# A change to a kernel

A Trainium2 kernel in raw Bass. Each change is traced through the code before it is run; then its result is given, and at the end why.

## The inputs

From the reference program:

~~~python
D_MODEL = 1024
BATCH = 1
SEQ = 256
DEPTH = 2
HEAD_DIM = 64
LRU_WIDTH = D_MODEL // 2
LRU_BLOCKS = LRU_WIDTH // HEAD_DIM
SB_HEADS = D_MODEL // 256
FOX_HEADS = D_MODEL // 256
SB_WIDTH = SB_HEADS * HEAD_DIM
FOX_WIDTH = FOX_HEADS * HEAD_DIM
D_MIX = LRU_WIDTH + SB_WIDTH + FOX_WIDTH
CONV_WIDTH = 4
LRU_C = 8.0
D_FF = 2816
Q_BLOCK = 128
N_SUB = 3
EPS = 1e-6
SPLIT_SIZES = (LRU_WIDTH, LRU_WIDTH,
               SB_WIDTH, SB_WIDTH, SB_WIDTH,
               FOX_WIDTH, FOX_WIDTH, FOX_WIDTH,
               FOX_HEADS)
N_IN = sum(SPLIT_SIZES)
SPLIT_POINTS = tuple(int(v) for v in np.cumsum(SPLIT_SIZES)[:-1])
CHUNK = 64
NEG_INF = -1e30
N_MIXERS = 4
GROUP_W = D_MODEL // N_MIXERS
D_MIX_2 = N_MIXERS * GROUP_W
POOL_WINDOWS = (2, 4, 8, 16)
N_POOL_GROUPS = len(POOL_WINDOWS)
POOL_GROUP = GROUP_W // N_POOL_GROUPS
CA_HEADS = GROUP_W // HEAD_DIM
CA_LEFT_CHUNKS = 8
CA_MAX_REL = 256
CA_REL_SIZE = CHUNK + CA_MAX_REL
SA_HEADS = GROUP_W // HEAD_DIM
def setup_inputs(seed=0):
    out = dict(first_inputs(seed))
    for name, value in second_inputs(seed + 1).items():
        if name != "x":
            out[name + "_2"] = value
    return out
def setup_inputs(seed=0):
    import zlib
    import numpy as np
    out = dict(_drawn_inputs(seed))
    spreads = {}
    factors = {'b_rgate': 8.0,
     'b_igate': 8.0,
     'g_mix_2': 3.311,
     'pool_scale_2': 4.66,
     'ca_rel_2': 2.877,
     'mla_g_cq_2': 8.0,
     'mla_g_ckv_2': 7.61,
     'g_group_2': 4.321,
     'g_ffn_2': 4.576}
    for name, (base, spread) in spreads.items():
        noise = np.random.default_rng([zlib.crc32(name.encode()), seed]).standard_normal(out[name].shape)
        drawn = base * np.exp(spread * noise) if base else spread * noise
        out[name] = jnp.asarray(drawn.astype(out[name].dtype))
    for name, factor in factors.items():
        out[name] = (out[name] * factor).astype(out[name].dtype)
    return out
~~~

## The kernel

This version passes the check below. Parts that the changes do not touch are left out, as marked.

~~~python
from contextlib import ExitStack
import numpy as np
import concourse.bass as bass
from concourse import mybir
F32 = mybir.dt.float32
F32R = mybir.dt.float32r
ALU = mybir.AluOpType
ACT = mybir.ActivationFunctionType
AX = mybir.AxisListType
D = 1024
S = 256
KD = 8
# ... lines 13 to 22 left out
LNEXP = "natural_log_exp_and_others"
def columns(spec):
    at, out = 0, {}
    for name, n in spec:
        out[name] = at
        at += n
    return out, at
CONST_SPEC = [("ident", 128), ("ones", 128), ("eps", 1), ("one", 1), ("bd", 128), ("ntri", 128), ("partner", 96), ("rev", 128), ("cos", 256), ("sin", 256),
              ("cnt", 512), ("causal", 128), ("nones", 128), ("chunk", 256), ("sbpos", 128), ("sb01", 128),
              ("onehot", 320)]
CONST, NCONST = columns(CONST_SPEC)
FIRST = CONST["bd"]
VEC_SPEC = [("c", 8), ("c2", 8), ("gfinal", 8), ("t5", 4)]
for _l in range(2):
    VEC_SPEC += [(f"bada{_l}", 72), (f"gnorm{_l}", 24), (f"convw{_l}", 16), (f"convb{_l}", 4), (f"br{_l}", 4),
                 (f"bi{_l}", 4), (f"lam{_l}", 4), (f"gmix{_l}", 8), (f"gqk{_l}", 2), (f"bf{_l}", 1),
                 (f"bmod{_l}", 48), (f"g2mix{_l}", 8), (f"gcq{_l}", 2), (f"gckv{_l}", 1),
                 (f"ggroup{_l}", 8), (f"gffn{_l}", 8), (f"wf{_l}", 32)]
VEC, NVEC = columns(VEC_SPEC)
SUBS = [("ffn", 0, 0), ("mix1", 0, 1), ("ffn", 0, 2), ("ffn", 1, 0), ("mix1", 1, 1), ("ffn", 1, 2),
        ("mix2", 0, 0), ("ffn", 0, 1), ("mix2", 1, 0), ("ffn", 1, 1)]
NSUB = len(SUBS)
NTICK = {"ffn": 33, "mix1": 14, "mix2": 14}
FIRST_ADA = 8
ADA_N = (21, 3, 20, 20, 3, 20, 3, 20, 2, 0)
NADA = 120
FFN_AT = {n: j for j, n in enumerate(n for n in range(NSUB) if SUBS[n][0] == "ffn")}
ATT0 = {1: 0, 4: 2, 6: 4, 8: 10}
# ... lines 51 to 60 stand in the diff
    if SUBS[n][0] == "ffn":
        at = [q for q in halves if q * NTICK["ffn"] // len(halves) == t]
    else:
        at = [q for q in halves if ADA_AT[SUBS[n][0]][q // 2] == t]
    return [(first + q // 2, q % 2) for q in at]
def build(nc, A):
    ctx = ExitStack()
    with ctx:
        def sb(name, shape, dtype=F32):
            return ctx.enter_context(nc.sbuf_tensor(name, shape, dtype))
        def sem(name):
            return ctx.enter_context(nc.semaphore(name))
        PS = ctx.enter_context(nc.psum_tensor("PS", [128, 8, 512], F32))
        ring = sb("ring", [128, NSLOT, SLOT])
        X = sb("X", [128, KD, S])
        HH = sb("HH", [128, KD, S], F32R)
        HL = sb("HL", [128, KD, S], F32R)
        WH = sb("WH", [128, NSPLIT, HALF], F32R)
        WL = sb("WL", [128, NSPLIT, HALF], F32R)
        WFH = sb("WFH", [128, 2, 32], F32R)
        WFL = sb("WFL", [128, 2, 32], F32R)
        SQ = sb("SQ", [128, KD, S])
        CN = sb("CN", [128, NCONST])
        VC = sb("VC", [128, NVEC])
        MOD = sb("MOD", [128, 240])
        AB = sb("AB", [128, 96])
        SM_ = sb("SMALL", [128, 160])
        R = sb("R", [128, S])
# ... lines 89 to 98 left out
        s_hi, s_lo, s_half = sem("s_hi"), sem("s_lo"), sem("s_half")
# ... lines 100 to 107 left out
        s_proj = sem("s_proj")
# ... lines 109 to 123 left out
        s_o, s_oss, s_od, s_ot, s_oh, s_ol = (sem("s_" + k) for k in ("o", "oss", "od", "ot", "oh", "ol"))
        s_op2, s_xp = sem("s_op2"), sem("s_xp")
# ... lines 126 to 140 left out
        for n, (kind, l, j) in enumerate(SUBS):
            UNIT0.append(len(units))
            if kind == "mix1":
                units += [(A[f"win{l}"][i], HALF) for i in range(8)] + [(A[f"winv{l}"][i], HALF) for i in range(2)]
                units += [(A[f"wout{l}"][i], HALF) for i in range(4)]
            elif kind == "mix2":
# ... lines 147 to 153 left out
        loads = [("ada", i) for i in range(FIRST_ADA)] + [("unit", 0)]
        for n in range(NSUB):
            for t in range(NTICK[SUBS[n][0]]):
                if UNIT0[n] + t + 1 < len(units):
                    loads.append(("unit", UNIT0[n] + t + 1))
                loads += [("ada", i) for i, j in ada_halves(n, t) if j == 0]
        place = {load: p for p, load in enumerate(loads)}
        def ada_source(i):
            return (f"ada{i // 36}", i % 36) if i < 72 else (f"mod{(i - 72) // 24}", (i - 72) % 24)
# ... lines 163 to 238 left out
        OT = [SQ[:, 4 + i, :] for i in range(4)]
        OUT = SCR[:, 0:2048].rearrange("p (t d) -> p t d", t=2)
        stat = [SM_[:, 32 + 16 * i:48 + 16 * i] for i in range(4)]
        spl = SM_[:, 96:112]
        ca = SM_[:, 0:16]
        def ca_of(j):
            return SM_[:, j:j + 1]
        cb = SM_[:, 16:32]
        def softmax_of(t):
            return v3(P_SM[t], 4)
        def softmax2_of(a, t):
            n = 128 * (t + 1)
            return P2_SM[a % 2][:, 0:4 * n].rearrange("p (h k) -> p h k", h=4)
        def score_bank(n, b, t):
            w = 128 * (t + 1)
            return PS[:, b:b + t + 1, :].rearrange("p a s -> p (a s)").rearrange("p (h k) -> p h k", h=4)
        def depth_of(n):
            return NF if SUBS[n][0] == "ffn" else KD
        def down_half(n):
            return 2 * UNIT0[n + 1] - KD * depth_of(n) // 8
        def ends_in(n, u):
            kt = depth_of(n)
            return [c for c in range(KD) if (kt * c + kt - 1) // 16 == u]
        def summed(n, c):
            last = depth_of(n) * (c + 1) - 1
            if last % 8 == 7:
                return s_half, down_half(n) + last // 8 + 1
            return s_op, 6 * FFN_AT[n] + c + 1 - (c > 3)
# ... lines 267 to 276 stand in the diff
            return f"gmix{SUBS[n][1]}" if SUBS[n][0] == "mix1" else f"ggroup{SUBS[n][1]}"
        block = ctx.enter_context(nc.Block())
        @block.sync
        def _(e):
            e.dma_start(VC[:, :], A["vecs"]).then_inc(s_vec, 16)
            e.dma_start(CN[:, 0:FIRST], A["consts"][:, 0:FIRST]).then_inc(s_const, 16)
            e.dma_start(x_rows, A["x"].rearrange("(t p) d -> p t d", p=128)).then_inc(s_xload, 16)
            for p, (kind, i) in enumerate(loads):
                if p >= NSLOT:
                    was, j = loads[p - NSLOT]
                    if was == "ada":
                        e.wait_ge(s_mod, j + 1)
                    else:
                        e.wait_ge(s_lo, 2 * j + 2)
                if kind == "ada":
                    name, j = ada_source(i)
                    e.dma_start(ring[:, p % NSLOT, :], A[name][j]).then_inc(s_slot[p % NSLOT], 16)
                else:
                    source, n = units[i]
                    e.dma_start(ring[:, p % NSLOT, 0:2 * n], source).then_inc(s_slot[p % NSLOT], 16)
                if p == 14:
                    e.dma_start(CN[:, FIRST:], A["consts"][:, FIRST:]).then_inc(s_const_rest, 16)
            for t in range(2):
                for g in range(2):
                    e.wait_ge(s_proj, 40 + 2 * t + g + 1)
                    e.dma_start(A["out"][128 * t:128 * t + 128, 512 * g:512 * g + 512],
                                OUT[:, t, 512 * g:512 * g + 512]).then_inc(s_out, 16)
            e.wait_ge(s_out, 64)
        @block.gpsimd
        def _(e):
# ... lines 307 to 317 left out
            for n, (kind, l, _) in enumerate(SUBS):
                if kind == "mix1":
                    e.wait_ge(s_hl, 8 * n + 1)
                    e.dma_start(SW1[:, :], A[f"gates{l}"]).then_inc(s_gates, 16)
                if kind == "mix2":
# ... lines 323 to 346 left out
        def _(e):
# ... lines 348 to 374 left out
            def columns(n, u, b, freed, between=None):
                if freed:
                    e.wait_ge(s_proj, PROJ0[n] + freed)
                cols(2 * UNIT0[n] + 2 * u, n, PS[:, b, 0:256], u == 0)
                if between:
                    between()
                cols(2 * UNIT0[n] + 2 * u + 1, n, PS[:, b, 256:512], False)
            def tokens(n, u, b, freed, between):
                e.wait_ge(s_proj, PROJ0[n] + freed)
                for i in range(2):
                    h = 2 * UNIT0[n] + 2 * u + i
                    wh, wl = (v3(w, 4) for w in half_of(h))
                    e.wait_ge(s_hi, h + 1)
                    for t in range(2):
                        out, q = PS[:, b, 256 * t:256 * t + 256], slice(128 * t, 128 * t + 128)
                        for k in range(4):
                            mm(out, HH[:, 4 * i + k, q], wh[:, k, :], start=i == 0 and t == 0 and k == 0, stop=False, skip=True)
                            mm(out, HL[:, 4 * i + k, q], wh[:, k, :], start=False, stop=False, skip=True)
                    e.wait_ge(s_lo, h + 1)
                    for t in range(2):
                        out, q = PS[:, b, 256 * t:256 * t + 256], slice(128 * t, 128 * t + 128)
                        for k in range(4):
                            last = mm(out, HH[:, 4 * i + k, q], wl[:, k, :], start=False, stop=i == 1 and k == 3, skip=True)
                    last.then_inc(s_half, 1)
                    if i == 0:
                        between()
            def turned_out(n, o):
                e.wait_ge(s_od, o + 1)
                if o > OUT0[n]:
                    e.wait_ge(s_ol, o)
                for c in range(2):
# ... lines 406 to 412 stand in the diff
                    if r == 0 and c >= 2:
                        e.wait_ge(s_xp, m8 + c - 1)
                    if r == 1 and c in (2, 3):
                        e.wait_ge(s_xp, m8 + c + 5)
                    if r == 1 and c >= 4:
                        e.wait_ge(s_x, 8 * n + c - 3)
                    for j, k in enumerate(ks):
                        i = len(ks) * c + j
                        h = hr + i // 8
                        wh, wl = (v3(w, KD) for w in half_of(h))
                        if i % 8 == 0:
                            e.wait_ge(s_hi, h + 1)
                        if c == 0 and SUBS[n][0] == "mix1" and k < 4:
                            e.wait_ge(s_gnl, 4 * SUBS[n][1] + k + 1)
                        elif c == 0:
                            e.wait_ge(s_ol, tile_ready(n, k))
                        mm(out, wh[:, i % 8, :], YH[:, k, :], start=j == 0, stop=False)
                        mm(out, wh[:, i % 8, :], YL[:, k, :], start=False, stop=False)
                        if i % 8 == 0:
                            e.wait_ge(s_lo, h + 1)
                        last = mm(out, wl[:, i % 8, :], YH[:, k, :], start=False, stop=j == len(ks) - 1)
                        if i % 8 == 7:
                            last.then_inc(s_half, 1)
                        elif j == len(ks) - 1:
                            last.then_inc(s_op2, 1)
                    for step in between.get(c, ()):
                        step()
            def out_proj(n, xh, xl, ready):
                kt = depth_of(n)
                h0 = down_half(n)
# ... lines 443 to 474 left out
            def mixer1(n):
                l = SUBS[n][1]
                a0, r0, p0, o0 = ATT0[n], TR0[n], PROJ0[n], OUT0[n]
# ... lines 478 to 494 left out
                def head_sums():
                    e.wait_ge(s_fxsq, l + 1)
                    e.wait_ge(s_fabs, l + 1)
                    for k in range(4):
                        last = mm(PS[:, 6 + k // 2, 256 * (k % 2):256 * (k % 2) + 256], bd, v3(FSQ, 4)[:, k, :])
                    last.then_inc(s_fxss, 1)
# ... lines 501 to 510 left out
                def fox_turn(t):
                    e.wait_ge(s_aex, a0 + t + 1)
                    for kt in range(t + 1):
                        r = t + kt
                        if r == 1:
                            e.wait_ge(s_gnr, l + 1)
                        if r == 2:
                            e.wait_ge(s_apt, r0 + 1)
                        for h in range(4):
                            last = e.transpose(PS[:, 6 + r % 2, 128 * h:128 * h + 128], softmax_of(t)[:, h, 128 * kt:128 * kt + 128], ident)
                        last.then_inc(s_atr, 1)
                def fox_values():
                    e.wait_ge(s_apt, r0 + 3)
                    e.wait_ge(s_proj, p0 + 9)
# ... lines 525 to 530 left out
                def stick_scores(p):
                    e.wait_ge(s_aex, a0 + p + 1)
                    for h in (2 * p, 2 * p + 1):
                        z = PS[:, 2 + h, 0:384]
                        mm(z[:, 0:256], SBK[:, h, 0:128], SBQ[:, p, :], start=True, stop=False, skip=True)
                        last = mm(z[:, 256:384], SBK[:, h, 128:256], SBQ[:, p, 128:256], start=False, stop=False, skip=True)
                    last.then_inc(s_z, 1)
# ... lines 538 to 541 left out
                        mm(c, ntri, s_, start=False, stop=False, skip=True)
                        mm(c[:, 128:256], nones, s_[:, 256:384], start=False, stop=False, skip=True)
                        last = mm(v3(c, 3)[:, 0:3:2, :], ident,
                                  const("sbpos").rearrange("p (o k) -> p o k", o=1).to_broadcast([128, 2, 128]),
                                  start=False, stop=True, skip=True)
                    last.then_inc(s_cum, 1)
                def stick_values(t):
                    e.wait_ge(s_ze, 2 * l + 2)
                    e.wait_ge(s_proj, p0 + 10)
                    for h in range(4):
                        for kt in range(t + 1):
                            q = 128 * (t + kt)
                            last = mm(PS[:, 2 + t, 64 * h:64 * h + 64], SBL[h // 2][:, h % 2, q:q + 128], SBV[:, kt, 64 * h:64 * h + 64],
                                      start=kt == 0, stop=kt == t)
                    last.then_inc(s_spv, 1)
                def recurrence_sums():
                    e.wait_ge(s_gnsq, l + 1)
                    for k in range(4):
                        last = mm(PS[:, 7, 0:256], ones, GT[:, k, :], start=k == 0, stop=k == 3)
                    last.then_inc(s_gnss, 1)
                def beside_sbv():
                    fox_turn(1)
                    stick_scores(1)
                    stick_sums(0)
                columns(n, 0, 0, 0)
                columns(n, 1, 1, 0)
                columns(n, 2, 0, 1, lambda: (gate(0), gate(1)))
                columns(n, 3, 1, 2, lambda: (gate(2), gate(3)))
# ... lines 570 to 576 stand in the diff
                e.wait_ge(s_fsel, 32)
# ... lines 578 to 597 stand in the diff
                    sum_square(n + 1, c)
            def bias_of_distance():
                mm(PS[0:4, 0, 0:320], VC[0:32, VEC["t5"]:VEC["t5"] + 4], const("onehot", None, 32)).then_inc(s_t5mm, 1)
            def mixer2(n):
                l = SUBS[n][1]
                h0 = 2 * UNIT0[n]
                a0, r0, p0, o0 = ATT0[n], TR0[n], PROJ0[n], OUT0[n]
                def latent(u, b, freed):
                    e.wait_ge(s_proj, p0 + freed)
                    out = PS[:, b, 0:256]
                    for i in range(2):
                        h = h0 + 2 * u + i
                        wh, wl = (v3(w, 4) for w in half_of(h))
                        e.wait_ge(s_hi, h + 1)
                        for k in range(4):
                            mm(out, wh[:, k, :], HH[:, 4 * i + k, :], start=i == 0 and k == 0, stop=False)
                            mm(out, wh[:, k, :], HL[:, 4 * i + k, :], start=False, stop=False)
                        e.wait_ge(s_lo, h + 1)
                        for k in range(4):
                            last = mm(out, wl[:, k, :], HH[:, 4 * i + k, :], start=False, stop=i == 1 and k == 3)
                        last.then_inc(s_half, 1)
                def index_scores(t, g):
                    m = 128 * (t + 1)
                    per = 512 // m
                    u = 6 * l + (g if t == 0 else 2 + g)
                    if u >= 6 * l + 2:
                        e.wait_ge(s_relu, u - 1)
                    for j in range(per):
# ... lines 626 to 708 left out
                def attend(a, t, r, o, of):
                    e.wait_ge(s_apt, r)
                    if o > o0:
                        e.wait_ge(s_o, o)
# ... lines 713 to 717 left out
                def pooled(t, o):
                    e.wait_ge(s_poolw, 32 * (l + 1))
                    e.wait_ge(s_pmix, l + 1)
                    e.wait_ge(s_o, o)
# ... lines 722 to 730 left out
                columns(n, 0, 0, 0)
                columns(n, 1, 1, 0)
                columns(n, 2, 0, 1)
                columns(n, 3, 1, 2)
                e.wait_ge(s_proj, p0 + 3)
# ... lines 736 to 742 left out
                e.wait_ge(s_proj, p0 + 4)
# ... lines 744 to 748 left out
                columns(n, 5, 1, 4, beside_saq)
                latent_sums()
                columns(n, 6, 0, 5, lambda: (keys(), values_of_latent()))
# ... lines 752 to 764 left out
                def beside_cak():
                    pooled(1, o0 + 3)
                    turn(a0 + 2, 0, r0 + 3)
                    turned_out(n, o0 + 1)
                    attend(a0 + 2, 0, r0 + 4, o0 + 4, of_sa)
                    turned_out(n, o0 + 2)
                    sa_score(a0 + 3, 1)
                columns(n, 7, 1, 6, beside_caq)
                attend(a0, 0, r0 + 1, o0, of_mla)
                tokens(n, 8, 0, 7, beside_cav)
                attend(a0 + 1, 1, r0 + 3, o0 + 2, of_mla)
                turned_out(n, o0)
                columns(n, 9, 1, 8, beside_cak)
                turned_out(n, o0 + 3)
                turn(a0 + 3, 1, r0 + 4)
                turned_out(n, o0 + 4)
                e.wait_ge(s_toe_ca, 64 * (l + 1))
                e.wait_ge(s_proj, p0 + 10)
# ... lines 783 to 787 left out
                turned_out(n, o0 + 5)
                out_round(n, 0, {
                    1: (lambda: turned_out(n, o0 + 6),),
                    2: (lambda: turn(a0 + 5, 1, r0 + 7),),
                    4: (lambda: attend(a0 + 5, 1, r0 + 9, o0 + 7, of_ca),),
                    6: (lambda: turned_out(n, o0 + 7),),
# ... lines 794 to 812 left out
            for n, (kind, l, _) in enumerate(SUBS):
                if n == 1:
                    e.wait_ge(s_const_rest, 16)
                if kind == "mix1":
                    mixer1(n)
                elif kind == "mix2":
# ... lines 819 to 832 left out
        def _(e):
# ... lines 834 to 840 left out
            def hi(u):
                if u >= len(units):
                    return
                w = units[u][1]
                e.wait_ge(*landed(("unit", u)))
                for i in (2 * u, 2 * u + 1):
                    if i >= NSPLIT:
                        e.wait_ge(s_half, i - NSPLIT + 1)
                    e.activation(half_of(i)[0], slot_of(("unit", u))[:, w * (i % 2):w * (i % 2) + w], ACT.Copy).then_inc(s_hi, 1)
# ... lines 850 to 861 left out
            def down(n):
                for u in range(NTICK[SUBS[n][0]])[-depth_of(n) // 2:]:
                    hi(UNIT0[n] + u + 1)
                    for c in ends_in(n, u - (NTICK[SUBS[n][0]] - depth_of(n) // 2)):
                        e.wait_ge(s_x, 8 * n + c + 1)
                        square(n + 1, c)
            def ffn(n):
                j = FFN_AT[n]
                for f in range(NF):
                    hi(UNIT0[n] + f + 1)
# ... lines 872 to 883 left out
            def tile_scale(n, o):
                ss, rs = SM_[:, 112 + o % 2:113 + o % 2], SM_[:, 114 + o % 2:115 + o % 2]
                e.wait_ge(s_o, o + 1)
# ... lines 887 to 889 left out
            def tile_out(n, o):
                at, t = OTILES[SUBS[n][0]][o - OUT0[n]]
# ... lines 892 to 896 left out
            def mixer1(n):
                l = SUBS[n][1]
                u0, h0 = UNIT0[n], 2 * UNIT0[n]
                a0, r0, p0, o0 = ATT0[n], TR0[n], PROJ0[n], OUT0[n]
                def projected(u, out, b, scale=1.0):
                    e.wait_ge(s_half, h0 + 2 * u + 2)
                    e.activation(out, pair(b), ACT.Copy, scale=scale).then_inc(s_proj, 1)
# ... lines 904 to 910 left out
                def stick_logs(p):
                    z, l_ = PS[:, 2 + 2 * p:4 + 2 * p, 0:384], SBL[p]
                    e.wait_ge(s_z, 2 * l + p + 1)
                    step(e.activation(l_, z, ACT.Abs))
                    step(e.activation(l_, l_, ACT.Exp, scale=-1.0))
                    e.activation(l_, l_, ACT.Ln, bias=one, scale=1.0).then_inc(s_zl, 1)
# ... lines 917 to 930 left out
                hi(u0 + 1)
                e.wait_ge(s_zero1, 4)
                projected(0, LX[:, 0:2, 3:259], 0)
                hi(u0 + 2)
                projected(1, LX[:, 2:4, 3:259], 1)
                hi(u0 + 3)
                gate_out(0)
                gate_out(1)
                projected(2, LG[:, 0:2, :], 0)
                hi(u0 + 4)
                gate_out(2)
                gate_out(3)
                projected(3, LG[:, 2:4, :], 1)
                e.wait_ge(s_proj, p0 + 4)
                e.activation(GT, LG, ACT.Square).then_inc(s_gelusq, 1)
                hi(u0 + 5)
                e.wait_ge(s_sig, 4 * l + 4)
                e.wait_ge(s_prep, 1)
                for i in range(4):
                    c = 8 * l + i
                    e.activation(TT[:, i, :], G[:, i, 0, :], ACT.Tanh, scale=spl[:, c:c + 1])
                e.wait_ge(s_gelup, l + 1)
                e.activation(GT, GT, ACT.Sigmoid, scale=2.0 * GELU_C).then_inc(s_lrut, 1)
                projected(4, FXR[:, 0:2, :], 0)
                hi(u0 + 6)
                lnexp()
                for i in range(4):
                    c = 8 * l + i
                    last = e.activation(AA[:, i, :], G[:, i, 0, :], ACT.Exp, scale=spl[:, c + 4:c + 5])
                last.then_inc(s_lrue, 1)
                e.wait_ge(s_fabs, l + 1)
                step(e.activation(F1, F1, ACT.Exp, scale=-1.0))
                e.activation(F1, F1, ACT.Ln, bias=one[0:4, :], scale=1.0).then_inc(s_fln, 1)
# ... lines 964 to 973 stand in the diff
                step(e.activation(sq, ms, ACT.Ln, bias=eps, scale=1.0 / 64))
                e.activation(sq, sq, ACT.Exp, scale=-0.5).then_inc(s_fxr, 1)
                projected(6, SBQ, 0, 0.125)
                hi(u0 + 8)
                e.wait_ge(s_ylru, l + 1)
                e.activation(GT, LG, ACT.Square).then_inc(s_gnsq, 1)
                e.wait_ge(s_half, h0 + 16)
                spread(SBK, 1).then_inc(s_proj, 1)
# ... lines 982 to 994 stand in the diff
                for k in range(4):
                    e.wait_ge(s_gny, 4 * l + k + 1)
                    e.activation(YH[:, k, :], LG[:, k, :], ACT.Copy).then_inc(s_gnh, 1)
                stick_weights(0)
# ... lines 999 to 1012 stand in the diff
                for c in range(KD):
                    e.wait_ge(s_x, 8 * n + c + 1)
                    square(n + 1, c)
            def mixer2(n):
                l = SUBS[n][1]
                u0, h0 = UNIT0[n], 2 * UNIT0[n]
                a0, r0, p0, o0 = ATT0[n], TR0[n], PROJ0[n], OUT0[n]
                def landed_in(u):
                    e.wait_ge(s_half, h0 + 2 * u + 2)
                def projected(u, out, b, scale=1.0):
                    landed_in(u)
                    e.activation(out, pair(b), ACT.Copy, scale=scale).then_inc(s_proj, 1)
                def by_head(dst, b):
                    src = pair(b)
                    e.activation(dst[0:64, 0:4:2, :], src[0:64, :, :], ACT.Copy)
                    return e.activation(dst[0:64, 1:4:2, :], src[64:128, :, :], ACT.Copy)
                def positive(t, g):
                    m = 128 * (t + 1)
                    per = 512 // m
                    u = 6 * l + (g if t == 0 else 2 + g)
                    e.wait_ge(s_tk, u + 1)
                    rl = RL[t][:, 0:8 * m].rearrange("p (h k) -> p h k", h=8)
                    e.activation(rl[:, g * per:(g + 1) * per, :], v3(PS[:, 4 + u % 2, :], per), ACT.Relu).then_inc(s_relu, 1)
                def exponents2(a, t, scale, turns):
                    p3, s3, st = softmax2_of(a, t), score_bank(n, 2, t), stat[a % 2]
                    at = 4 if a < a0 + 2 else 0
                    e.wait_ge(s_amx, a + 1)
                    e.wait_ge(s_atr, turns)
                    for h in range(4):
# ... lines 1042 to 1049 left out
                hi(u0 + 1)
                projected(0, IQ[:, 0:2, :], 0)
                hi(u0 + 2)
                projected(1, IQ[:, 2:4, :], 1)
                hi(u0 + 3)
# ... lines 1055 to 1060 left out
                e.activation(SAK[64:128, 1, :], PS[0:64, 0, 0:256], ACT.Copy).then_inc(s_proj, 1)
                hi(u0 + 4)
# ... lines 1063 to 1066 left out
                e.activation(MSQ[:, 0:2, :], pair(1), ACT.Square).then_inc(s_proj, 1)
# ... lines 1068 to 1072 left out
                hi(u0 + 5)
                landed_in(4)
                e.activation(MSQ[:, 2, :], PS[:, 0, 0:256], ACT.Square).then_inc(s_msq, 1)
                e.activation(CKV, PS[:, 0, 0:256], ACT.Copy).then_inc(s_proj, 1)
# ... lines 1077 to 1080 left out
                hi(u0 + 6)
# ... lines 1082 to 1089 left out
                hi(u0 + 7)
# ... lines 1091 to 1095 left out
                hi(u0 + 8)
# ... lines 1097 to 1100 left out
                hi(u0 + 9)
# ... lines 1102 to 1107 left out
                hi(u0 + 10)
# ... lines 1109 to 1120 left out
                e.activation(CAK[64:128, 1:4:2, :], src[64:128, :, :], ACT.Copy).then_inc(s_proj, 1)
                hi(u0 + 11)
# ... lines 1123 to 1132 left out
                hi(u0 + 12)
# ... lines 1134 to 1137 left out
                hi(u0 + 13)
                tile_out(n, o0 + 7)
                hi(u0 + 14)
# ... lines 1141 to 1154 left out
            hi(0)
            for n, (kind, l, _) in enumerate(SUBS):
# ... lines 1157 to 1164 left out
                if kind == "mix1":
                    mixer1(n)
                elif kind == "mix2":
# ... lines 1168 to 1171 left out
            for t in range(2):
                for g in range(2):
                    e.wait_ge(s_xt, 8 + 2 * t + g + 1)
                    e.activation(OUT[:, t, 512 * g:512 * g + 512], PS[:, 2 * t + g, :], ACT.Copy).then_inc(s_proj, 1)
        @block.vector
        def _(e):
# ... lines 1178 to 1189 left out
            def lo(u):
                if u >= len(units):
                    return
                w = units[u][1]
                taken.append(("unit", u))
                for i in (2 * u, 2 * u + 1):
                    wh, wl = half_of(i)
                    e.wait_ge(s_hi, i + 1)
                    tt(wl, slot_of(("unit", u))[:, w * (i % 2):w * (i % 2) + w], wh.bitcast(F32), ALU.subtract).then_inc(s_lo, 1)
            def ada_half(i, j):
                if j == 0:
                    taken.append(("ada", i))
                    e.wait_ge(*landed(("ada", i)))
                bias = vec(f"bada{i // 36}", 2 * (i % 36) + j) if i < 72 else vec(f"bmod{(i - 72) // 24}", 2 * ((i - 72) % 24) + j)
                w = slot_of(("ada", i))[:, D * j:D * j + D]
# ... lines 1205 to 1208 left out
            def ada(n, t):
                for i, j in ada_halves(n, t):
                    ada_half(i, j)
# ... lines 1212 to 1226 left out
            def gates(n):
                gcol = MOD[:, 24 * n + 16:24 * n + 24]
                e.wait_ge(s_mod, 12 * n + 12)
                if n < 6 and SUBS[n][0] == "ffn":
                    step(ts(gcol, gcol, 1.0, 0.5, ALU.add, ALU.mult))
                elif n < 6:
                    step(ts(gcol, gcol, 1.0, None, ALU.add, None))
# ... lines 1234 to 1238 left out
            def down(n):
                kind = SUBS[n][0]
                gates(n)
                first = NTICK[kind] - depth_of(n) // 2
                for t in range(first, NTICK[kind]):
                    lo(UNIT0[n] + t + 1)
                    for c in ends_in(n, t - first):
                        residual(n, c)
                    ada(n, t)
            def ffn(n):
                j = FFN_AT[n]
                for f in range(NF):
                    lo(UNIT0[n] + f + 1)
# ... lines 1252 to 1255 left out
                    ada(n, f)
# ... lines 1257 to 1290 left out
            def tile_rest(n, o):
                at, t = OTILES[SUBS[n][0]][o - OUT0[n]]
                q = slice(128 * t, 128 * t + 128)
                e.wait_ge(s_oh, o + 1)
                for c in range(2):
                    last = stt(YL[:, at + c, q], PS[:, 7, 256 + 128 * c:384 + 128 * c], vec(gains_of(n), at + c),
                               YH[:, at + c, q].bitcast(F32), ALU.mult, ALU.subtract)
                last.then_inc(s_ol, 1)
            def partial(n, c):
                e.wait_ge(*summed2(n, 0, c))
                stt(X[:, c, :], out_bank2(0, c), MOD[:, 24 * n + 16 + c:24 * n + 17 + c], X[:, c, :], ALU.mult,
                    ALU.add).then_inc(s_xp, 1)
            def mixer1(n):
                l = SUBS[n][1]
                u0 = UNIT0[n]
                a0, r0, p0, o0 = ATT0[n], TR0[n], PROJ0[n], OUT0[n]
                cw, cbv = VEC[f"convw{l}"], VEC[f"convb{l}"]
                F0, F1 = FT[0:4, 0, :], FT[0:4, 1, :]
                def conv(i):
                    e.wait_ge(s_proj, p0 + i // 2 + 1)
# ... lines 1311 to 1327 left out
                def fox_tile(t):
# ... lines 1329 to 1332 left out
                    tt(v3(OT[t], 4), v3(PS[:, 6 + t, 0:256], 4),
                       st[:, 12:16].rearrange("p (h o) -> p h o", o=1).to_broadcast([128, 4, 64]), ALU.mult).then_inc(s_o, 1)
                def stick_tile(t):
                    e.wait_ge(s_spv, 2 * l + t + 1)
                    e.tensor_copy(OT[2 + t], PS[:, 2 + t, 0:256]).then_inc(s_o, 1)
                def stick_softplus(p):
                    s_ = SBS[p]
                    e.wait_ge(s_zl, 2 * l + p + 1)
                    step(stt(s_, PS[:, 2 + 2 * p:4 + 2 * p, 0:384], 0.0, SBL[p], ALU.max, ALU.add))
                    for h in range(2):
                        diag = v3(s_[:, h, :], 3)[:, 0:3:2, :]
                        last = tt(diag, diag, const("sb01").rearrange("p (o k) -> p o k", o=1).to_broadcast([128, 2, 128]), ALU.mult)
                    last.then_inc(s_zs, 1)
                lo(u0 + 1)
                ada(n, 0)
                lo(u0 + 2)
                conv(0)
                conv(1)
                lo(u0 + 3)
                conv(2)
                conv(3)
                lo(u0 + 4)
                ada(n, 3)
                e.wait_ge(s_gelusq, l + 1)
                step(ts(GT, GT, 0.044715, 1.0, ALU.mult, ALU.add))
                tt(GT, GT, LG, ALU.mult).then_inc(s_gelup, 1)
                lo(u0 + 5)
                e.wait_ge(s_sig, 4 * l + 4)
                tt(U, U, G[:, :, 1, :], ALU.mult)
                e.wait_ge(s_wf, l + 1)
                step(ts(F0, PS[0:4, 6, 0:256], VC[0:4, VEC[f"bf{l}"]:VEC[f"bf{l}"] + 1], None, ALU.add, None))
                stt(F1, F0, -1.0, F0, ALU.mult, ALU.max).then_inc(s_fabs, 1)
# ... lines 1365 to 1371 stand in the diff
                stt(TT, q, 1.0, TT, ALU.add, ALU.mult).then_inc(s_om, 1)
                e.wait_ge(s_fln, l + 1)
                step(stt(F0, F0, 0.0, F1, ALU.min, ALU.subtract))
                step(e.tensor_tensor_scan(F1, F0, F0, 0.0, ALU.add, ALU.bypass))
                e.wait_ge(s_zero1, 4)
                every = F1.rearrange("p (o s) -> p o s", o=1).to_broadcast([4, 4, 256])
                ts(FK[64:68, :, :], every, -1.0, None, ALU.mult, None)
                ts(FQ[96:100, :, :], every, 1.0, None, ALU.mult, None).then_inc(s_F, 1)
                e.wait_ge(s_mult, l + 1)
                step(tt(TT, TT, U, ALU.mult))
                for i in range(3):
                    e.tensor_tensor_scan(U[:, i, :], AA[:, i, :], TT[:, i, :], 0.0, ALU.mult, ALU.add)
                step(e.tensor_tensor_scan(U[:, 3, :], AA[:, 3, :], TT[:, 3, :], 0.0, ALU.mult, ALU.add))
                lo(u0 + 7)
                tt(LG, U, GT, ALU.mult).then_inc(s_ylru, 1)
                head_norms()
                lo(u0 + 8)
                maxima(0)
                maxima(1)
                lo(u0 + 9)
                e.wait_ge(s_gnr, l + 1)
# ... lines 1393 to 1398 stand in the diff
                    e.wait_ge(s_gnh, 4 * l + k + 1)
                    tt(YL[:, k, :], LG[:, k, :], YH[:, k, :].bitcast(F32), ALU.subtract).then_inc(s_gnl, 1)
                fox_tile(0)
                fox_tile(1)
                lo(u0 + 11)
                diagonal(n, o0)
# ... lines 1405 to 1425 stand in the diff
                    e.wait_ge(*summed2(n, 1, c))
                    stt(X[:, c, :], out_bank2(1, c), MOD[:, 24 * n + 16 + c:24 * n + 17 + c], X[:, c, :], ALU.mult,
                        ALU.add).then_inc(s_x, 1)
            def mixer2(n):
                l = SUBS[n][1]
                u0 = UNIT0[n]
                a0, r0, p0, o0 = ATT0[n], TR0[n], PROJ0[n], OUT0[n]
                rq = SM_[:, 118:120]
                def index_sum(t):
                    m = 128 * (t + 1)
                    rl = RL[t][:, 0:8 * m].rearrange("p (h k) -> p h k", h=8)
                    sc = SC[t][:, 0:m]
                    e.wait_ge(s_sav, l + 1)
                    for h in range(8):
                        e.wait_ge(s_relu, 6 * l + (h // 4 + 1 if t == 0 else 3 + h // 2))
                        ins = stt(sc, rl[:, h, :], IW[:, t, h:h + 1], chunk_of[t] if h == 0 else sc, ALU.mult, ALU.add)
                        if h < 7:
                            step(ins)
                    ins.then_inc(s_wsum, 1)
                def largest(t, rounds):
                    m = 128 * (t + 1)
                    m8 = stat[2 + t][:, 0:8]
                    for r in rounds:
                        src = SC[t][:, 0:m] if r == 0 else WK[t][:, 0:m]
                        if r == 0:
                            e.wait_ge(s_wsum, 2 * l + t + 1)
                        step(e.max(m8, src))
                        step(e.match_replace(WK[t][:, 0:m], m8, src, LOWEST))
# ... lines 1454 to 1458 left out
                def key_turn():
                    cos, sin = const("cos"), const("sin")
                    k1, k2 = ROT[64:96, 0:256], ROT[64:96, 256:512]
                    e.wait_ge(s_proj, p0 + 3)
# ... lines 1463 to 1492 left out
                def attended2(a, o):
# ... lines 1494 to 1498 left out
                    tt(v3(OT[o % 4], 4), v3(PS[:, 6, 0:256], 4),
                       st[:, 12:16].rearrange("p (h o) -> p h o", o=1).to_broadcast([128, 4, 64]), ALU.mult).then_inc(s_o, 1)
                def pooled(t, o):
                    e.wait_ge(s_poolmm, 2 * l + t + 1)
                    tile_free(o)
                    tt(OT[o % 4], PS[:, 6, 0:256], PSR, ALU.mult).then_inc(s_o, 1)
                def pool_sums(part):
                    cnt = v3(const("cnt"), 2)
                    if part == 0:
                        e.wait_ge(s_zero2, 9)
                        e.wait_ge(s_proj, p0 + 7)
# ... lines 1510 to 1523 left out
                lo(u0 + 1)
                ada(n, 0)
                lo(u0 + 2)
                ada(n, 1)
                lo(u0 + 3)
                ada(n, 2)
                lo(u0 + 4)
# ... lines 1531 to 1533 left out
                lo(u0 + 5)
# ... lines 1535 to 1537 left out
                lo(u0 + 6)
                latent_norm()
                largest(0, (3, 4, 5))
                lo(u0 + 7)
# ... lines 1542 to 1544 left out
                lo(u0 + 8)
# ... lines 1546 to 1551 left out
                lo(u0 + 9)
# ... lines 1553 to 1558 left out
                tile_rest(n, o0)
# ... lines 1560 to 1563 left out
                lo(u0 + 10)
                tile_rest(n, o0 + 1)
                diagonal(n, o0 + 3)
                attended2(a0 + 2, o0 + 4)
                tile_rest(n, o0 + 2)
                diagonal(n, o0 + 4)
                maxima2(a0 + 3, 1)
                tile_rest(n, o0 + 3)
                lo(u0 + 11)
                tile_rest(n, o0 + 4)
# ... lines 1574 to 1578 left out
                tile_rest(n, o0 + 5)
                diagonal(n, o0 + 6)
                gates(n)
                partial(n, 0)
                lo(u0 + 12)
                partial(n, 1)
                tile_rest(n, o0 + 6)
                partial(n, 2)
                partial(n, 3)
                attended2(a0 + 5, o0 + 7)
                partial(n, 4)
                diagonal(n, o0 + 7)
                partial(n, 5)
                lo(u0 + 13)
                partial(n, 6)
                tile_rest(n, o0 + 7)
                partial(n, 7)
                lo(u0 + 14)
                e.wait_ge(s_xp, 8 * MIX_AT[n] + 8)
# ... lines 1598 to 1613 left out
            lo(0)
            for n, (kind, l, _) in enumerate(SUBS):
# ... lines 1616 to 1618 left out
                if kind == "mix1":
                    mixer1(n)
                elif kind == "mix2":
# ... lines 1622 to 1671 left out
def lay_out(a):
# ... lines 1673 to 1691 left out
    for l in range(2):
# ... lines 1693 to 1709 left out
        out[f"ada{l}"] = turned(a["w_ada"][l])
# ... lines 1711 to 1722 left out
        out[f"wout{l}"] = np.concatenate([blocks(wo[list(ks)].reshape(-1, 1024)) for ks in ROUNDS["mix1"]])
# ... lines 1724 to 1728 left out
        out[f"gates{l}"] = np.ascontiguousarray(g.transpose(2, 0, 1, 3)).reshape(128, 1024)
# ... lines 1730 to 1755 left out
        out[f"wout2_{l}"] = np.concatenate([blocks(w[list(ks)].reshape(-1, 1024)) for ks in ROUNDS["mix2"]])
# ... lines 1757 to 1782 left out
~~~

## The check

Each version is built for the chip and then run in the instruction-level simulator with its race detector on. The run must end, and the outputs must be finite and agree with the reference within bounds. A version can fail by a data race, a semaphore race, a deadlock, NaN or inf, wrong values, a read of memory that it has not written, or a refusal by the build. The simulator fills memory that was never written with NaN and refuses most reads of bytes that still belong to an earlier tile.

## Change 1, to the kernel above

~~~diff
--- before.py
+++ after.py
@@ -51,10 +51,10 @@
 TR0 = {1: 0, 4: 3, 6: 6, 8: 15}
 MIX_AT = {1: 0, 4: 1, 6: 2, 8: 3}
 PROJ0 = {1: 0, 4: 10, 6: 20, 8: 30}
-ROUNDS = {"mix1": ((0, 1, 2, 3, 6, 7), (4, 5)), "mix2": ((6, 7, 0, 1, 4, 5), (2, 3))}
+ROUNDS = {"mix1": ((0, 1, 2, 3), (6, 7, 4, 5)), "mix2": ((6, 7, 0, 1, 4, 5), (2, 3))}
 OTILES = {"mix1": ((6, 0), (6, 1), (4, 0), (4, 1)), "mix2": ((6, 0), (0, 0), (6, 1), (0, 1), (4, 0), (4, 1), (2, 0), (2, 1))}
 OUT0 = {1: 0, 4: 4, 6: 8, 8: 16}
-ADA_AT = {"mix1": (0, 3, 5), "mix2": (0, 1, 2)}
+ADA_AT = {"mix1": (0, 3, 8), "mix2": (0, 1, 2)}
 def ada_halves(n, t):
     first = FIRST_ADA + sum(ADA_N[:n])
     halves = range(2 * ADA_N[n])
@@ -267,10 +267,13 @@
         def tile_ready(n, k):
             return OUT0[n] + max(i for i, (at, _) in enumerate(OTILES[SUBS[n][0]]) if at == k - k % 2) + 1
         def summed2(n, r, c):
-            last = (6 * c + 5, 49 + 2 * c)[r]
+            k, k0 = (len(ROUNDS[SUBS[n][0]][i]) for i in (r, 0))
+            last = (k0 * KD if r else 0) + k * c + k - 1
             if last % 8 == 7:
                 return s_half, down_half(n) + last // 8 + 1
-            return s_op2, 12 * MIX_AT[n] + 6 * r + c + 1 - (c > 3)
+            if SUBS[n][0] == "mix1":
+                return s_op2, 8 * SUBS[n][1] + 4 * r + c // 2 + 1
+            return s_op2, 16 + 12 * SUBS[n][1] + 6 * r + c + 1 - (c > 3)
         def out_bank2(r, c):
             return PS[:, ((0, 1), (2, 3, 0, 1))[r][c % (2, 4)[r]], 0:256]
         def gains_of(n):
@@ -406,7 +409,7 @@
                     last = mm(PS[:, 7, 256 + 128 * c:384 + 128 * c], OT[o % 4][:, 128 * c:128 * c + 128], DG[o % 2])
                 last.then_inc(s_ot, 1)
             def out_round(n, r, between):
-                ks, hr = ROUNDS[SUBS[n][0]][r], down_half(n) + 6 * r
+                ks, hr = ROUNDS[SUBS[n][0]][r], down_half(n) + r * len(ROUNDS[SUBS[n][0]][0])
                 m8 = 8 * MIX_AT[n]
                 for c in range(KD):
                     out = out_bank2(r, c)
@@ -570,7 +573,8 @@
                 forget()
                 columns(n, 4, 0, 3)
                 columns(n, 5, 1, 4)
-                columns(n, 6, 0, 5, head_sums)
+                columns(n, 6, 0, 5)
+                head_sums()
                 columns(n, 7, 1, 6)
                 e.wait_ge(s_fox, l + 1)
                 e.wait_ge(s_F, l + 1)
@@ -578,20 +582,22 @@
                 e.wait_ge(s_sig, 4 * l + 4)
                 fox_score(0)
                 fox_score(1)
-                e.wait_ge(s_proj, p0 + 7)
-                tokens(n, 8, 0, 7, lambda: (recurrence_sums(), fox_turn(0)))
-                e.wait_ge(s_proj, p0 + 8)
-                stick_scores(0)
+                def beside_fxv():
+                    e.wait_ge(s_proj, p0 + 8)
+                    stick_scores(0)
+                    recurrence_sums()
+                    fox_turn(0)
+                tokens(n, 8, 0, 7, beside_fxv)
                 tokens(n, 9, 1, 8, beside_sbv)
                 fox_values()
                 stick_sums(1)
-                turned_out(n, o0)
-                turned_out(n, o0 + 1)
-                stick_values(0)
-                stick_values(1)
                 out_round(n, 0, {
-                    1: (lambda: turned_out(n, o0 + 2),),
-                    2: (lambda: turned_out(n, o0 + 3),),
+                    0: (lambda: e.wait_ge(s_proj, p0 + 10),),
+                    1: (lambda: turned_out(n, o0), lambda: turned_out(n, o0 + 1)),
+                    2: (lambda: stick_values(0), lambda: stick_values(1)),
+                    5: (lambda: turned_out(n, o0 + 2),),
+                    6: (lambda: turned_out(n, o0 + 3),),
+                    7: (lambda: e.wait_ge(s_o, o0 + 4),),
                 })
                 out_round(n, 1, {c: (lambda c=c: sum_square(n + 1, c - 3),) for c in range(3, KD)})
                 for c in range(KD - 3, KD):
@@ -964,10 +970,10 @@
                 e.wait_ge(s_om, l + 1)
                 e.activation(TT, TT, ACT.Sqrt).then_inc(s_mult, 1)
                 projected(5, FXR[:, 2:4, :], 1)
-                hi(u0 + 7)
                 sq = v3(FSQ, 4)
                 e.wait_ge(s_proj, p0 + 6)
                 e.activation(sq, FXR, ACT.Square).then_inc(s_fxsq, 1)
+                hi(u0 + 7)
                 lnexp()
                 e.wait_ge(s_fxss, l + 1)
                 ms = v3(PS[:, 6:8, :].rearrange("p a s -> p (a s)"), 4)
@@ -982,13 +988,13 @@
                 hi(u0 + 9)
                 exponents(0)
                 exponents(1)
+                stick_logs(0)
                 e.wait_ge(s_gnss, l + 1)
                 step(e.activation(GT[:, 0, :], PS[:, 7, 0:256], ACT.Ln, bias=eps, scale=1.0 / 512))
                 e.activation(GT[:, 0, :], GT[:, 0, :], ACT.Exp, scale=-0.5).then_inc(s_gnr, 1)
                 by_keys(0)
                 projected(8, FXV, 0)
                 hi(u0 + 10)
-                stick_logs(0)
                 by_keys(1)
                 by_keys(2)
                 stick_logs(1)
@@ -999,14 +1005,14 @@
                 projected(9, SBV, 1)
                 tile_scale(n, o0)
                 tile_scale(n, o0 + 1)
+                hi(u0 + 11)
                 stick_weights(1)
-                hi(u0 + 11)
                 tile_out(n, o0)
                 tile_out(n, o0 + 1)
+                hi(u0 + 12)
                 tile_scale(n, o0 + 2)
                 tile_scale(n, o0 + 3)
                 tile_out(n, o0 + 2)
-                hi(u0 + 12)
                 tile_out(n, o0 + 3)
                 hi(u0 + 13)
                 hi(u0 + 14)
@@ -1365,7 +1371,6 @@
                 e.wait_ge(s_lrut, l + 1)
                 tt(GT, GT, LG, ALU.mult)
                 lo(u0 + 6)
-                ada(n, 5)
                 q = G[:, :, 0, :]
                 e.wait_ge(s_lrue, l + 1)
                 step(tt(q, AA, AA, ALU.mult))
@@ -1393,6 +1398,7 @@
                 for k in range(4):
                     stt(LG[:, k, :], LG[:, k, :], vec(f"gmix{l}", k), GT[:, 0, :], ALU.mult, ALU.mult).then_inc(s_gny, 1)
                 stick_softplus(0)
+                ada(n, 8)
                 lo(u0 + 10)
                 stick_softplus(1)
                 for k in range(4):
@@ -1405,21 +1411,23 @@
                 diagonal(n, o0 + 1)
                 tile_rest(n, o0)
                 tile_rest(n, o0 + 1)
+                gates(n)
+                partial(n, 0)
+                partial(n, 1)
+                lo(u0 + 12)
+                partial(n, 2)
                 stick_tile(0)
                 stick_tile(1)
-                gates(n)
+                partial(n, 3)
                 diagonal(n, o0 + 2)
+                partial(n, 4)
                 diagonal(n, o0 + 3)
-                partial(n, 0)
-                lo(u0 + 12)
+                partial(n, 5)
                 tile_rest(n, o0 + 2)
-                partial(n, 1)
+                partial(n, 6)
                 tile_rest(n, o0 + 3)
-                for c in range(2, 6):
-                    partial(n, c)
+                partial(n, 7)
                 lo(u0 + 13)
-                partial(n, 6)
-                partial(n, 7)
                 lo(u0 + 14)
                 e.wait_ge(s_xp, 8 * MIX_AT[n] + 8)
                 for c in range(KD):
~~~

### Trace

1. Hunks in order.
   - `ROUNDS["mix1"]` becomes 4+4 contraction tiles and `ADA_AT["mix1"]` becomes (0, 3, 8).
   - `summed2` gets general indices and new `s_op2` bases.
   - `out_round`'s `hr` uses the round length.
   - PE: `head_sums` moves after `columns(n, 6, ...)`. `stick_scores(0)` moves inside `tokens(n, 8, ...)`. The tile turns and `stick_values` move inside round 0.
   - ACT: `hi(u0 + 7)` comes after `s_fxsq`, `stick_logs(0)` before the `s_gnss` wait, and `hi(u0 + 11)`, `hi(u0 + 12)` earlier.
   - DVE: `ada(n, 5)` becomes `ada(n, 8)`, and partials interleave with stick tiles, diagonals and `tile_rest`.

2. Weight indices. `down_half(n)` = 2·(u0+14) − 8·8/8 = 2·u0+20. Round 0 has i = 4c+j, from 0 to 31, so halves 20..23. Round 1 has `hr` + 4, so halves 24..27. Four `wout` units give exactly eight halves, and `lay_out` builds from the same `ROUNDS`. For mix2, `hr` + 6 is unchanged. The indices agree.

3. `s_op2` counts. In mix1, i%8 == 7 falls on odd c, which increments `s_half`; c = 0, 2, 4, 6 increment `s_op2`, 4 per round and 8 per mixer. `summed2` gives 8l+4r+c//2+1: c=0 gives 1, c=6 gives 4, and round 1 c=0 gives 5. Mixers run mix1, mix1, mix2, mix2, so mix2 starts at 16. Its rounds skip c=3 and c=7, leaving 6 each, and c=4 gives 16+4+1−(1)+... by the formula 16+c+1−1 = 20, the fourth increment. Correct. For odd c in round 1, `last` = 32+4c+3; c=1 gives 39, so half index 4. Correct. For mix2 round 1, 48+2c+1 equals the old 49+2c.

4. The ada tick. Halves 0..5 go to ticks 0, 3, 8 by q//2. `loads` places the last one after unit u0+9. DVE runs `lo(u0 + 9)`, then `ada(n, 8)`, then `lo(u0 + 10)`, so consumption order equals load order. `gates(1)` needs `s_mod` 24 and 8+21 were already there; `gates(4)` needs 60 and 72 were there. The scratch of `ada_half` stands in left-out lines.

5. Does moving `head_sums` create a cycle? PE waits `s_fxsq`; ACT reaches it after `projected(5)`, which needs only columns 5. `hi(u0 + 7)` follows and is needed by columns 7, after `head_sums`. ACT then waits `s_fxss`, which needs columns 6 with `hi(u0 + 6)` and `lo(u0 + 6)`, both earlier. `s_fabs`, which DVE raises after reading bank 6, is still waited for. No cycle.

6. Does `stick_logs(0)` before `s_gnr` hang? It needs `s_z`, so PE must finish half 16 of `tokens(n, 8, ...)`: `hi(u0 + 8)` is earlier on ACT, and `lo(u0 + 8)` precedes `maxima`. `beside_fxv` then needs `s_proj` p0+8 (the `SBK` spread) and `s_aex` a0+1 (`exponents(0)`), both earlier on ACT. The removed `s_proj` p0+7 wait stays inside `tokens` as freed 7. `recurrence_sums` and `fox_turn(0)` then run, `s_gnss` arrives, and DVE gets `s_gnr`. Banks 2 and 3 have the same `s_aex` wait as before. It closes.

7. Does the earlier write of `SBL[0]` strike live data? It now precedes `recurrence_sums` and `fox_turn(0)` on PE, which read `GT` and `softmax_of(0)`. The addresses of `SBL`, `P_SM` and `GT` are in left-out lines; no printed line shows an overlap. `s_ylru` and the score waits already cover the recurrence and score operands. This stays an unproved risk, not a finding.

8. Round 0 banks. c=0 writes bank 0, freed by `projected(8)`: `fox_values` waits p0+9. c=1 writes bank 1, and the step after c=0 waits p0+10, after `projected(9)`. c≥2 waits `s_xp` for the partial of c−2. `stick_values` writes banks 2 and 3 after `s_ze` 2l+2, so both weight reads are over. Round 1 c=0 and c=1 write banks 2 and 3; the step after c=7 waits `s_o` o0+4, raised by `stick_tile(1)` after its read. Round 1 c=2 and 3 wait `s_xp` m8+7 and m8+8. The PSUM pages' same-bank collision is fenced.

9. Turns and bank 7. After c=1, PE waits `s_od` o0+1; DVE raises it after both fox tiles read banks 6 and 7. `turned_out(o0 + 1)` waits `s_ol` o0+1, hence `tile_rest(o0)`, hence `tile_out(o0)` on ACT. ACT first needs `s_cum` for `stick_weights(1)`, and `stick_sums(1)` precedes `out_round`. DVE issued `diagonal(o0 + 1)` before `tile_rest(o0)`. Closed.

10. Middle of round 0. c=2 needs `partial(0)`, after `tile_rest(o0 + 1)`; ACT issues both `tile_out` before `hi(u0 + 12)`. DVE then runs `partial(0)`, `partial(1)`, `lo(u0 + 12)`. `hi(u0 + 12)` writes halves 24 and 25. `NSPLIT` is left out; with 3, the old order would wait on half 22, whose c=3 needed `partial(1)` after `lo(u0 + 12)`, a hang, so the passing code implies at least 4. With 4, half 21 must be done, which is c=3, needing only `partial(1)`. That is before the `lo`, so no cycle.

11. Later trips. c=4 needs `partial(2)`; the stick tiles need `s_spv`, after c=2. c=5 needs `partial(3)`. `turned_out(o0 + 2)` needs `diagonal(o0 + 2)`, whose scale ACT computes right after `hi(u0 + 12)`. c=6 needs `partial(4)`; `turned_out(o0 + 3)` needs `tile_rest(o0 + 2)`, after `partial(5)`, which waits on c=5. c=7 needs `partial(5)`. All are available.

12. Round 1. `ks` starts at 6: `tile_ready` gives o0+2 for 6 and 7, o0+4 for 4 and 5. `hi(u0 + 13)` needs half 23, c=7. `hi(u0 + 14)` needs half 25, round 1 c=3, which needs `s_xp` m8+8; DVE has finished `partial(7)` before `lo(u0 + 13)`. c=4 needs `s_x`, after `lo(u0 + 14)`. It runs. `DG[o % 2]` and the two scale columns are reused only after `tile_rest` and `s_o` of the earlier tile.

13. The forecast is a pass. The riskiest printed access is the reuse of banks 2 and 3 by round 1, closed by `e.wait_ge(s_o, o0 + 4)`. What remains open is possible aliasing of `SBL[0]` in unseen lines.

Verdict before the run: it passes the check (chance of passing: 82 in 100).

### Result

The version passed the check.

## Why change 1 passed

A near version failed with a data race:

~~~text
PsumBankConflict: PSUM bank conflict (core 0): PE WRITE(PS) and the earlier Activation READ(PS) both use PSUM bank 1, partitions 0-31, and nothing orders them: the earlier instruction is Activation instruction #241 and engine PE is only synchronized with Activation instructions through #239.
Prior Instruction I-16062 : ACT Activation wait:S[s_half]>=86 out=[dt.float32@SCR_set+8704:[[22284, 128], [1, 512]]] in=[dt.float32@PS_set+512:[[4096, 128], [1, 512]], 0, 1, 0] func=ActivationFunctionType.Copy  update:S[s_proj]++1
[cut]
~~~

From that version to this one:

~~~diff
--- before.py
+++ after.py
@@ -593,7 +593,10 @@
                 stick_sums(1)
                 out_round(n, 0, {
+                    0: (lambda: e.wait_ge(s_proj, p0 + 10),),
                     1: (lambda: turned_out(n, o0), lambda: turned_out(n, o0 + 1)),
                     2: (lambda: stick_values(0), lambda: stick_values(1)),
-                    5: (lambda: turned_out(n, o0 + 2), lambda: turned_out(n, o0 + 3)),
+                    5: (lambda: turned_out(n, o0 + 2),),
+                    6: (lambda: turned_out(n, o0 + 3),),
+                    7: (lambda: e.wait_ge(s_o, o0 + 4),),
                 })
                 out_round(n, 1, {c: (lambda c=c: sum_square(n + 1, c - 3),) for c in range(3, KD)})
@@ -1010,7 +1013,7 @@
                 tile_scale(n, o0 + 2)
                 tile_scale(n, o0 + 3)
-                hi(u0 + 13)
                 tile_out(n, o0 + 2)
                 tile_out(n, o0 + 3)
+                hi(u0 + 13)
                 hi(u0 + 14)
                 for c in range(KD):
@@ -1421,9 +1424,9 @@
                 diagonal(n, o0 + 3)
                 partial(n, 5)
+                tile_rest(n, o0 + 2)
+                partial(n, 6)
+                tile_rest(n, o0 + 3)
+                partial(n, 7)
                 lo(u0 + 13)
-                partial(n, 6)
-                tile_rest(n, o0 + 2)
-                partial(n, 7)
-                tile_rest(n, o0 + 3)
                 lo(u0 + 14)
                 e.wait_ge(s_xp, 8 * MIX_AT[n] + 8)
~~~

The easiest break is round 0's second output tile. `out_bank2(0, 1)` is bank 1, the bank that `projected(9, SBV, 1)` still has to read. `out_round` itself waits on `s_xp` only from `c >= 2`, and `fox_values` waits on `s_proj` only for `p0 + 9`, which frees bank 0.

In the kernel before the change, `stick_values(0)` stood before `out_round(n, 0, ...)`, and its `e.wait_ge(s_proj, p0 + 10)` covered bank 1. The change moves `stick_values` to after c = 2, so that cover goes. The new entry `0: (lambda: e.wait_ge(s_proj, p0 + 10),)` restores it, because `out_round` runs the steps under key 0 of `between` after the matmuls of c = 0 and before those of c = 1.

The near version lacks that entry. Its message names an Activation Copy of 512 floats from `PS_set+512`, which is bank 1, waiting for `s_half>=86`. With UNIT0[1] = 33, h0 = 66 and h0 + 2·9 + 2 = 86, so the read is `projected(9, SBV, 1)` of the first mix1. PE was synchronized only through #239, and the read is #241. The PE instruction is cut from the message; it is likely the first matmul of c = 1.

The rule is the message's own. The Trainium skill's PSUM page agrees: TensorE and ScalarE on one bank and quadrant at once collide.

The trace in hindsight. The forecast was right. Step 8 decided it: it names c = 1, bank 1, `projected(9)` and the step after c = 0 that waits for p0 + 10. The near version lacks two waits, this one and the `s_o` wait after c = 7, and this is the one that orders the read in the message. Step 13 ranked the reuse of banks 2 and 3 as riskiest, while the near version's run broke on bank 1.

The open doubt of step 7, `SBL[0]` written earlier over bytes in left-out lines, is settled for the simulator by the pass; a chip run is not run. Step 10 inferred NSPLIT of at least 4 from the old order and then worked with 4, as did step 12; the constant is not printed. Step 9's `s_cum` wait in `stick_weights(1)` also lies in left-out lines.

To carry over. When a block is moved later on the PE queue, list the waits that go with it and check whether a matmul now ahead of it writes a PSUM bank that only one of those waits had freed.
